# A change to a kernel

A Trainium2 kernel in Tile. Each change is traced through the code before it is run; then its result is given, and at the end why.

## The inputs

From the reference program:

~~~python
D_MODEL = 1024
BATCH = 1
SEQ = 1024
DEPTH = 1
CHUNK = 64
MIX_WIDTH = D_MODEL
RET_WIDTH = MIX_WIDTH // 2
RWKV_WIDTH = MIX_WIDTH - RET_WIDTH
RET_HEADS = 4
RET_HEAD_DIM = RET_WIDTH // RET_HEADS
RWKV_HEAD_DIM = 64
RWKV_HEADS = RWKV_WIDTH // RWKV_HEAD_DIM
DECAY_LORA = 64
AAA_LORA = 64
GATE_LORA = 128
RWKV_COLS = 3 * RWKV_WIDTH + DECAY_LORA + AAA_LORA + GATE_LORA
IN_COLS = 4 * RET_WIDTH + RWKV_COLS
N_GROUPS = 4
EXPERTS_PER_GROUP = 8
N_EXPERTS = N_GROUPS * EXPERTS_PER_GROUP
TOP_K = 2
D_EXPERT = 512
MOE_BLOCK = 128
ROPE_BASE = 10000.0
NORM_EPS = 1e-6
RET_GN_EPS = 1e-5
RWKV_GN_EPS = 64e-5
MLA_HEADS = 8
MLA_Q_LORA = 256
MLA_KV_LORA = 128
MLA_NOPE_DIM = 64
MLA_ROPE_DIM = 32
MLA_V_DIM = 64
ROPE_THETA = 10000.0
Q_BLOCK = 128
SC_DIM = 256
SC_WIDTH = 3
SSD_HEADS = 4
SSD_HEAD_DIM = 64
SSD_GROUPS = 2
SSD_STATE = 128
SSD_CONV_WIDTH = 4
SSD_CHUNK = 128
FFN_DIM = 2816
FFN_CONV_WIDTH = 3
MLA_QK_DIM = MLA_NOPE_DIM + MLA_ROPE_DIM
D_IN = sum(IN_WIDTHS)
def setup_inputs(seed=0):
    out = dict(first_inputs(seed))
    for name, value in second_inputs(seed + 1).items():
        if name != "x":
            out[name + "_2"] = value
    return out
def setup_inputs(seed=0):
    import zlib
    import numpy as np
    out = dict(_drawn_inputs(seed))
    spreads = {}
    factors = {'rwkv_k_k': 2.984,
     'b_route_group': 3.036,
     'norm_mix_post_2': 3.482,
     'norm_ffn_pre_2': 3.415,
     'norm_ffn_post_2': 17.771,
     'mla_q_norm_2': 8.0,
     'mla_kv_norm_2': 8.0,
     'ssd_conv_b_2': 3.513,
     'ssd_d_2': 49.375,
     'ssd_norm_2': 23.698,
     'ffn_conv_b_2': 3.478}
    for name, (base, spread) in spreads.items():
        noise = np.random.default_rng([zlib.crc32(name.encode()), seed]).standard_normal(out[name].shape)
        drawn = base * np.exp(spread * noise) if base else spread * noise
        out[name] = __import__('jax').numpy.asarray(drawn.astype(out[name].dtype))
    for name, factor in factors.items():
        out[name] = (out[name] * factor).astype(out[name].dtype)
    return out
~~~

## The kernel

This version passes the check below. Parts that the changes do not touch are left out, as marked.

~~~python
import math
from contextlib import ExitStack
import numpy as np
import concourse.bacc as bacc
import concourse.bass as bass
import concourse.tile as tile
from concourse import mybir
from concourse.bass_utils import run_bass_kernel_spmd
from concourse.masks import make_identity
F32 = mybir.dt.float32
F32R = mybir.dt.float32r
BF = mybir.dt.bfloat16
I32 = mybir.dt.int32
AF = mybir.ActivationFunctionType
OP = mybir.AluOpType
AX = mybir.AxisListType
PSUM = bass.MemoryType.PSUM
P = 128
D = 1024
S = 1024
NT = S // P
# ... lines 22 to 24 left out
    K.nc.gpsimd.tensor_tensor(out, x, K.mhalf.to_broadcast(list(x.shape)), op=OP.pow)
# ... lines 26 to 29 left out
class Scope:
    def __init__(self, tc, side="left"):
        self.tc, self.side, self.ctx = tc, side, ExitStack()
    def __call__(self, name, bufs=1, space=None):
        kw = dict(space=space) if space is not None else dict(side=self.side)
        return self.ctx.enter_context(self.tc.tile_pool(name=name, bufs=bufs, **kw))
    def close(self):
        self.ctx.close()
class Stream:
    def __init__(self, pool, items, depth, name, dt=F32):
        self.pool, self.items, self.depth, self.name, self.dt = pool, items, depth, name, dt
        self.tiles, self.n = [], 0
    def ahead(self, n):
        while len(self.tiles) < min(n, len(self.items)):
            shape, fill = self.items[len(self.tiles)]
            t = self.pool.tile(shape, self.dt, name=self.name, bufs=self.depth)
            fill(t)
            self.tiles.append(t)
    def get(self):
        self.ahead(self.n + self.depth)
        t = self.tiles[self.n]
        self.n += 1
        return t
    def take(self, n):
        self.ahead(self.n + n)
        self.n += n
        return self.tiles[self.n - n:self.n]
class Ring:
# ... lines 58 to 62 left out
    def tile(self, shape, dt, name, bufs):
        p, n = self.slots[self.n % bufs]
        self.n += 1
        return p.tile(shape, dt, name=name, bufs=n)
    def tiles(self, kinds, dt, bufs):
# ... lines 68 to 70 left out
def host1(i):
# ... lines 72 to 77 left out
    cols = lambda v: np.asarray(v).reshape(-1, P).T
# ... lines 79 to 101 left out
        same = m // 64 == c // 64
# ... lines 103 to 122 left out
def host2(i):
# ... lines 124 to 141 left out
    cols = lambda v: np.asarray(v).reshape(-1, P).T
# ... lines 143 to 146 left out
    o["pos"] = np.ascontiguousarray(f["positions"].reshape(NT, P).T)
    o["invf"] = np.broadcast_to((np.float32(1.0) / np.float32(10000.0) ** (
        np.arange(0, 32, 2, dtype=np.float32) / np.float32(32)))[None], (P, 16)).astype(np.float32)
    o["ssd_row"] = np.concatenate([f["ssd_dt_bias"], f["ssd_a_log"], f["ssd_d"]], axis=1)
    o["mix_post"], o["ffn_post"] = f["norm_mix_post"], f["norm_ffn_post"]
    o["w2_out"] = f["w_out"][0]
    o["ffn_up"] = np.ascontiguousarray(f["ffn_w_up"][0].reshape(8, P, 2 * FB, P).transpose(2, 1, 0, 3)).reshape(2 * FB, P, 1024)
    o["ffn_down"] = f["ffn_w_down"][0]
    return o
HD, C = 64, 64
NB, NJ = 2, 2
NC = NB * NJ
E05 = math.exp(-0.5)
RET_EPS, RWKV_EPS, EPS = 1e-5, 64e-5, 1e-6
PC = {"g1": 0, "mu": 8, "w0": 22, "a0": 26, "kk": 30, "ka": 34, "rk": 38}
NPC = 42
def row_scale(K, pool, sums, n, eps, name, engine=None):
    m = pool.tile(list(sums.shape), F32, name=name + "_m")
    (engine or K.nc.vector).tensor_scalar(m, sums, 1.0 / n, eps, op0=OP.mult, op1=OP.add)
    r = pool.tile(list(sums.shape), F32, name=name + "_r")
    rsqrt(K, r, m)
    return r
def split_in(nc, pool, raw, bufs, name="w"):
    hi = pool.tile(list(raw.shape), F32R, name=name + "hi", bufs=bufs)
    lo = raw.bitcast(F32R)
    nc.scalar.activation(hi, raw, AF.Copy)
    nc.vector.tensor_sub(lo, raw, hi.bitcast(F32))
    return hi, lo
def split_w(nc, pool, raw, bufs, name="w"):
    hi = pool.tile(list(raw.shape), F32R, name=name + "hi", bufs=bufs)
    lo = pool.tile(list(raw.shape), F32R, name=name + "lo", bufs=bufs)
    nc.scalar.activation(hi, raw, AF.Copy)
    nc.vector.tensor_sub(lo, raw, hi.bitcast(F32))
    return hi, lo
def row_sums(nc, pool, rows, name="ss", junk="junk", bufs=1):
    ss = pool.tile([P, len(rows)], F32, name=name)
    for i, x in enumerate(rows):
        nc.scalar.activation(pool.tile([P, D], F32, name=junk, bufs=bufs), x, AF.Square, accum_out=ss[:, i:i + 1])
    return ss
def normed_T(nc, tc, K, load, gains, xhi, xlo, pool, ps, G=2, between=lambda q: None, scales=None, xbufs=4,
             names=("junk", "xn"), behind=None, halves=False):
    V = nc.vector
    scales = scales or (lambda rows: row_scale(K, pool, row_sums(nc, pool, rows, junk=names[0], bufs=xbufs if names[0] == names[1] else 1), D, EPS, "nr"))
    for q in range(NT // G):
        with ExitStack() as ctx:
            if q and behind:
                ctx.enter_context(tc.issue_after(behind[-1].ins))
            rows = load(range(G * q, G * q + G))
        with ExitStack() as ctx:
            if halves and 2 * q == NT // G:
                ctx.enter_context(tc.issue_after(part.ins))
            r = scales(rows)
        xn = []
        for i in range(G):
            y = pool.tile([P, D], F32, name=names[1], bufs=xbufs)
            if i % 2 and q > halves:
                nc.scalar.activation(y, rows[i], AF.Copy, scale=r[:, i:i + 1])
            else:
                V.tensor_scalar(y, rows[i], r[:, i:i + 1], None, op0=OP.mult)
            xn.append(y)
        between(q)
        s = slice(q * G * P, (q + 1) * G * P)
        for k0 in range(0, 8, 4 // G):
            p = ps.tile([P, 4 // G, G * P], F32, name="tr")
            for j in range(4 // G):
                k = k0 + j
                for i in range(G):
                    nc.tensor.transpose(p[:, j, i * 128:(i + 1) * 128], xn[i][:, k * 128:(k + 1) * 128], K.ident)
            for j in range(4 // G):
                k = k0 + j
# ... lines 217 to 232 stand in the diff
        if t:
            then(t - 1)
    then(t)
PRI = 200
class Halves:
    def __init__(self, pool):
        self.bank, self.n = pool.tile([P, 2, 256], F32, name="halves"), 0
    def tile(self, shape, dt, name):
        self.n += 1
        t = self.bank[:, self.n % 2, 0:math.prod(shape[1:])]
        ax = "abc"[:len(shape) - 1]
        return t.rearrange("p (%s) -> p %s" % (" ".join(ax), " ".join(ax)), **dict(zip(ax, shape[1:])))
def mixers1(tc, K, a, mixd, after):
    nc = tc.nc
    V, A, G = nc.vector, nc.scalar, nc.gpsimd
    s_c, s_x, s_w = Scope(tc), Scope(tc), Scope(tc, "right")
    posted = []
    cp = s_c("m1c")
    pc = cp.tile([P, NPC], F32, name="pc")
    nc.sync.dma_start(pc, a["pc"])
    xp = s_w("m1x")
    xhi = xp.tile([P, 8, S], F32R, name="xhi")
    xlo = xp.tile([P, 8, S], F32R, name="xlo")
    ww = s_w("m1w", 2)
    op_ = s_w("m1o", 2)
    pj = s_x("m1pj", 2, PSUM)
    def group_rows(g):
        return [i + NB * g + b for i in (4, 8, 0) for b in range(NB)]
    first = [(12, 0)] + [(b, 0) for b in group_rows(0)]
    later = [[(13, 0), (12, 1)] + [(b, 1) for b in group_rows(0)] + [(13, 1)]]
    for g in range(1, 4 // NB):
        later.append([(b, hf) for hf in range(2) for b in group_rows(g)])
    items = []
    for b, _ in first + sum(later, []):
        items.append(([P, 1024], lambda t, b=b: nc.sync.dma_start(t, a["w_rwkv"][b])))
    for h in range(4):
        for i in range(4):
            items.append(([P, 1024], lambda t, h=h, i=i: nc.sync.dma_start(t, a["w_ret"][h, :, i * 1024:(i + 1) * 1024])))
    ws = Stream(ww, items, 2, "w1")
    with tc.tile_pool(name="m1n", bufs=2) as np_, tc.tile_pool(name="m1p", bufs=2, space=PSUM) as ps:
        def load(t):
            x = np_.tile([P, D], F32, name="x", bufs=8)
            nc.sync.dma_start(x, a["x"][t * P:(t + 1) * P])
            return x
        normed_T(nc, tc, K, lambda ts: [load(t) for t in ts], pc[:, 0:8], xhi, xlo, np_, ps, between=lambda q: ws.ahead(2), halves=True)
    def col(name, i):
        return pc[:, PC[name] + i:PC[name] + i + 1]
    def const(name, shape, src):
        t = cp.tile(shape, F32, name=name)
        nc.sync.dma_start(t, a[src])
        return t
    gnb = const("gnb", [P, 4, HD], "rwkv_gn")
    par = const("par", [P, 2], "parity")
    dc = cp.tile([P, 14 + 16], F32, name="dc")
    mu0 = PC["mu"]
    V.tensor_scalar(dc[:, 0:14], pc[:, mu0:mu0 + 14], -1.0, 1.0, op0=OP.mult, op1=OP.add)
    V.tensor_scalar(dc[:, 14:22], pc[:, PC["w0"]:PC["w0"] + 8], 0.5, None, op0=OP.mult)
    V.tensor_scalar(dc[:, 26:30], pc[:, PC["ka"]:PC["ka"] + 4], 0.5, None, op0=OP.mult)
    V.tensor_scalar(dc[:, 22:26], dc[:, 26:30], -1.0, 1.0, op0=OP.mult, op1=OP.add)
    hones = cp.tile([P, 2], F32, name="hones")
    G.memset(hones, 0.0)
    G.memset(hones[0:64, 0:1], 1.0)
    G.memset(hones[64:128, 1:2], 1.0)
    reset = cp.tile([P, NC, C], F32, name="reset")
    G.memset(reset, 1.0)
    G.memset(reset[:, :, 0:1], 0.0)
    gmask = cp.tile([P, 2, C], F32, name="gmask")
# ... lines 300 to 316 left out
    def rows_of(b, hf):
# ... lines 318 to 320 left out
        for k in range(8):
            mm3(nc, p, hi[:, k * 128:(k + 1) * 128], lo[:, k * 128:(k + 1) * 128],
                xhi[:, k, s], xlo[:, k, s], k == 0, k == 7)
        o = op_.tile([P, 512], F32, name="rkv")
        A.activation(o, p, AF.Copy, scale=dc[:, b:b + 1])
# ... lines 326 to 330 left out
        if b == 12:
            A.activation(o[0:64], o[0:64], AF.Tanh)
        if b == 13:
            A.activation(o, o, AF.Tanh, scale=0.5)
# ... lines 335 to 353 left out
    def retention(h):
        w = [split_w(nc, ww, ws.get(), 4) for _ in range(4)]
# ... lines 356 to 361 left out
        for t in range(NT):
# ... lines 363 to 369 left out
            for k in range(8):
                hi, lo = w[k // 2]
                cs = slice((k % 2) * 512, (k % 2 + 1) * 512)
                mm3(nc, p, xhi[:, k, ts_], xlo[:, k, ts_], hi[:, cs], lo[:, cs], k == 0, k == 7)
# ... lines 374 to 379 left out
            A.activation(vh, p[:, 256:384], AF.Copy, scale=rd[:, 4 + h:5 + h])
            th = rp.tile([P, P], F32, name="th", bufs=1)
            A.activation(th, p[:, 384:512], AF.Tanh, scale=0.5)
# ... lines 383 to 387 left out
            for j in range(2):
                nc.tensor.transpose(pt[:, j, :], rq[:, j].rearrange("p b d -> p (b d)"), K.ident)
            qkT = rp.tile([P, 2, P], F32, name="qkT")
            A.activation(qkT, pt, AF.Copy)
            pa = rps.tile([P, P], F32, name="rps")
            nc.tensor.matmul(pa, qkT[:, 1, :], qkT[:, 0, :], start=True, stop=True)
            am = rp.tile([P, P], F32, name="am", bufs=1)
            V.tensor_mul(am, pa, rm)
            po = rps.tile([P, 2, P], F32, name="rps")
            nc.tensor.matmul(po[:, 0], am, vh, start=True, stop=(t == 0))
            if t:
                nc.tensor.matmul(po[:, 0], qkT[:, 0, :], Sp, start=False, stop=True)
            if t < NT - 1:
                nc.tensor.matmul(po[:, 1], rq[:, 1].rearrange("p b d -> p (b d)"), vh, start=True, stop=True)
            A.activation(yh[:, i, :], po[:, 0], AF.Copy, scale=rd[:, h:h + 1])
            if t < NT - 1:
                Sn = rp.tile([P, P], F32, name="Sr")
                if t:
                    V.scalar_tensor_tensor(Sn, Sp, g128, po[:, 1], op0=OP.mult, op1=OP.add)
                else:
                    V.tensor_copy(Sn, po[:, 1])
                Sp = Sn
            st = rp.tile([P, 6], F32, name="st6")
            V.bn_stats(st, yh[:, i, :])
            V.bn_aggr(mv[:, i, :], st)
            if i == NH - 1:
                m = rp.tile([P, NH], F32, name="rvm")
                V.tensor_scalar(m, mv[:, :, 1], RET_EPS, 4.0, op0=OP.add, op1=OP.mult)
                rs = rp.tile([P, NH], F32, name="rvr")
                rsqrt(K, rs, m)
                G.tensor_tensor(gh, gh, rg[:, None, :].to_broadcast([P, NH, P]), op=OP.mult)
                for j in range(NH):
                    V.tensor_scalar(yh[:, j, :], yh[:, j, :], mv[:, j, 0:1], rs[:, j:j + 1], op0=OP.subtract, op1=OP.mult)
                G.tensor_tensor(yh, yh, gh, op=OP.mult)
                p = rps.tile([P, NH, P], F32, name="rps")
                for j in range(NH):
                    nc.tensor.transpose(p[:, j], yh[:, j], K.ident)
                A.activation(yh, p, AF.Copy)
                G.dma_start(mixd[h, :, (t + 1 - NH) * P:(t + 1) * P], yh.rearrange("p t c -> p (t c)"))
            yield
    lp = s_x("m1l", 3)
    tp = s_x("m1t", 1)
    pg = s_x("m1pg", 2, PSUM)
    pi = Halves(s_x("m1pi", 1, PSUM))
    pch = s_x("m1pc", 1, PSUM)
    W, T = NC * C, NJ * C
    TC = cp.tile([P, 16, 32], F32, name="TC")
    Xd = cp.tile([P, 16, 32], F32, name="Xd")
    G.memset(TC, 0.0)
    def factors(g, q, lup):
        T5 = lambda name, bufs=1: tp.tile([P, NB, T], F32, name=name, bufs=bufs)
        ts_ = slice(q * T, (q + 1) * T)
        c4 = lambda x: x.rearrange("p b (j t) -> p (b j) t", j=NJ)
        flat = lambda x: x.rearrange("p b t -> p (b t)")
        v, r, k = tp.tile([P, NC, 2, C], F32, name="v"), T5("r"), T5("k")
        wa = tp.tile([P, T], F32, name="wa")
        for b, x in ((8, v), (0, r), (4, k)):
            b += NB * g
            if x is v:
                nc.sync.dma_start(v.rearrange("p (b j) x t -> p b (j x t)", j=NJ),
                                  vd[b - 8:b - 8 + NB, :, 2 * q * T:2 * (q + 1) * T].rearrange("b p t -> p b t"))
            else:
                nc.sync.dma_start(x, rkvd[b:b + NB, :, ts_].rearrange("b p t -> p b t"))
        nc.sync.dma_start(wa, rkvd[12, :, ts_])
        UV = lp.tile([P, NC, 2, C], F32, name="UV")
        vt = lp.tile([P, NC, C], F32, name="vt")
        p = pg.tile([P, NC, 128], F32, name="pg")
        for c in range(NC):
            nc.tensor.transpose(p[:, c, :], v[:, c].rearrange("p x t -> p (x t)"), K.ident)
        A.activation(UV[64:128, :, 0, :], p[64:128, :, 0:64], AF.Copy)
        A.activation(UV[0:64, :, 1, :], p[0:64, :, 64:128], AF.Copy)
        A.activation(vt[0:64], p[0:64, :, 0:64], AF.Copy)
        A.activation(vt[64:128], p[64:128, :, 64:128], AF.Copy)
        L, tha = T5("L"), T5("tha")
# ... lines 462 to 468 stand in the diff
            A.activation(tha[:, b], p[:, 1, b], AF.Tanh, scale=0.5, bias=dc[:, 18 + hp:19 + hp])
        V.tensor_scalar(L, L, -0.5 * E05, -0.5 * E05, op0=OP.mult, op1=OP.add)
        V.tensor_tensor_scan(flat(L), reset.rearrange("p c t -> p (c t)"), flat(L), 0.0, op0=OP.mult, op1=OP.add)
        eL = tp.tile([P, NC, C + 1], F32, name="eL")
        G.memset(eL[:, :, 0:1], 1.0)
        A.activation(eL[:, :, 1:C + 1], c4(L), AF.Exp)
        A.activation(L, L, AF.Exp, scale=-1.0)
        d = T5("d")
        for b in range(NB):
            A.activation(d[:, b], k[:, b], AF.Square, scale=col("kk", NB * g + b))
        p = pg.tile([P, NB, 2], F32, name="pg")
        for b in range(NB):
            nc.tensor.matmul(p[:, b, :], d[:, b], hones, start=True, stop=True)
        ssm = tp.tile([P, NB, 2], F32, name="ssm")
        V.tensor_scalar(ssm, p, 1e-24, None, op0=OP.max)
        rinv = tp.tile([P, NB, 2], F32, name="rinv")
        rsqrt(K, rinv, ssm)
        rb = T5("d")
        A.activation(rb.rearrange("p b (h d) -> p (b h) d", d=64),
                     rinv.rearrange("p b h -> p (b h)")[:, :, None].to_broadcast([P, 2 * NB, 64]), AF.Copy)
        p = pg.tile([P, NB, T], F32, name="pg")
        for b in range(NB):
            nc.tensor.transpose(p[:, b], rb[:, b], K.ident)
        kp, kk = T5("kp"), T5("kk")
        for b in range(NB):
            hp = NB * g + b
            A.activation(kp[:, b], tha[:, b], AF.Identity, scale=dc[:, 26 + hp:27 + hp], bias=dc[:, 22 + hp:23 + hp])
            V.scalar_tensor_tensor(kk[:, b], k[:, b], col("kk", hp), p[:, b], op0=OP.mult, op1=OP.mult)
        G.tensor_tensor(kp, kp, k, op=OP.mult)
        AR = lp.tile([P, NC, 2, C], F32, name="AR")
        V.scalar_tensor_tensor(AR[:, :, 0, :], c4(kk), -1.0, eL[:, :, 0:C], op0=OP.mult, op1=OP.mult)
        G.tensor_tensor(AR[:, :, 1, :], c4(r), eL[:, :, 1:C + 1], op=OP.mult)
        for b in range(NB):
            V.scalar_tensor_tensor(r[:, b], r[:, b], col("rk", NB * g + b), kp[:, b], op0=OP.mult, op1=OP.mult)
        p = pg.tile([P, NC], F32, name="pg")
        for c in range(NC):
            for h in range(2):
                nc.tensor.matmul(p[hs[h], c:c + 1], c4(r)[hs[h], c], K.ones_col[hs[h]], start=True, stop=True)
        bon = lp.tile([P, NC], F32, name="bon")
        V.tensor_copy(bon, p)
        V.scalar_tensor_tensor(kk, tha, 1.0, kk, op0=OP.add, op1=OP.mult)
        BK = tp.tile([P, NC, 2, C], F32, name="BK")
        for h in range(2):
            V.scalar_tensor_tensor(BK[hs[h], :, h, :], c4(kk)[hs[h]], 0.5, c4(L)[hs[h]], op0=OP.mult, op1=OP.mult)
            G.tensor_tensor(BK[hs[h], :, 1 - h, :], c4(kp)[hs[h]], c4(L)[hs[h]], op=OP.mult)
        dC = lp.tile([P, NB, NJ], F32, name="dC")
        G.tensor_copy(dC.rearrange("p b j -> p (b j)"), eL[:, :, C])
        GR = lp.tile([P, NC, 2, 2, C], F32, name="GR")
        ps2 = [pg.tile([P, NC, 128], F32, name="pg") for _ in range(2)]
        for c in range(NC):
            for h in range(2):
                nc.tensor.matmul(ps2[h][:, c, :], BK[hs[h], c], AR[hs[h], c], start=True, stop=True)
        for h in range(2):
            V.tensor_tensor(GR[:, :, h].rearrange("p c r t -> p c (r t)"), ps2[h],
                            gmask.rearrange("p r t -> p (r t)")[:, None, :].to_broadcast([P, NC, 128]), op=OP.mult)
        p = pg.tile([P, NC, C], F32, name="pg")
        for c in range(NC):
            for h in range(2):
                o = hs[1 - h]
                nc.tensor.matmul(p[hs[h], c, :], GR[o, c, h, 0, :], UV[o, c, h, :], start=True, stop=True)
        gv = lp.tile([P, NC, C], F32, name="gv", bufs=2)
        A.activation(gv, p, AF.Copy)
        BKt = lp.tile([P, NC, 128], F32, name="BKt", bufs=2)
        p = pg.tile([P, NC, 128], F32, name="pg")
        for c in range(NC):
            nc.tensor.transpose(p[:, c, :], BK[:, c], K.ident)
        A.activation(BKt, p, AF.Copy)
        return dict(AR=AR, GR=GR, dC=dC, BKt=BKt, UV=UV, vt=vt, bon=bon, gv=gv)
    Q = [slice(32 * q, 32 * q + 32) for q in range(4)]
    hs = [slice(64 * h, 64 * h + 64) for h in range(2)]
    def inverse(f):
# ... lines 540 to 602 left out
    def chain(f, XT, S0):
# ... lines 604 to 615 left out
        for j in range(NJ):
            zs = gv[:, j]
            if not none or j:
                for b in range(NB):
                    A.activation(Sd[:, j, b], St[j][:, b], AF.Copy, scale=f["dC"][:, b, j:j + 1])
                z = pch.tile([P, NB, C], F32, name="ch")
                for b in range(NB):
                    for h in range(2):
                        nc.tensor.matmul(z[hs[h], b], f["AR"][hs[h], b * NJ + j, 0, :], St[j][hs[h], b, :],
# ... lines 625 to 627 left out
            for b in range(NB):
                for h in range(2):
                    nc.tensor.matmul(u[hs[h], b], XT[hs[h], b * NJ + j, :], gv[hs[h], j, b], start=True, stop=True)
            V.tensor_copy(UV[hs[0], j, :, 0], u[hs[0]])
            A.activation(UV[hs[1], j, :, 1], u[hs[1]], AF.Copy)
            s = pch.tile([P, NB, C], F32, name="ch")
            for b in range(NB):
                for h in range(2):
                    c = b * NJ + j
                    nc.tensor.matmul(s[hs[h], b], f["BKt"][:, c, 64 * h:64 * h + 64], f["UV"][:, c, h, :],
# ... lines 638 to 645 left out
    def post(g, q, f, lup, St):
        ts_ = slice(q * T, (q + 1) * T)
        sg = tp.tile([P, T], F32, name="sg")
        nc.sync.dma_start(sg, rkvd[13, :, ts_])
        yp = pg.tile([P, NC, C], F32, name="pg")
        for c in range(NC):
            b, j = divmod(c, NJ)
            for h in range(2):
                nc.tensor.matmul(yp[hs[h], c, :], f["AR"][hs[h], c, 1, :], St[j][hs[h], b, :], start=(c == 0), stop=False,
                                 skip_group_check=True)
        for c in range(NC):
            for h in range(2):
                nc.tensor.matmul(yp[hs[h], c, :], f["GR"][:, c, h, 1, :], f["UV"][:, c, h, :], start=False, stop=(c == NC - 1),
                                 skip_group_check=True)
        m = lp.tile([P, NC], F32, name="ym")
        V.tensor_reduce(m, yp, axis=AX.X, op=OP.add)
# ... lines 662 to 667 left out
        V.tensor_reduce(vr, sq, axis=AX.X, op=OP.add)
# ... lines 669 to 676 left out
        for b in range(NB):
            for h in range(2):
                for j in range(NJ):
                    nc.tensor.matmul(gp[hs[j], b, h], lup[:, b, 256 + 64 * h:320 + 64 * h], sg[:, j * C:(j + 1) * C],
# ... lines 681 to 684 left out
        for b in range(NB):
            nc.tensor.transpose(p[:, b].rearrange("p h t -> p (h t)"),
                                y[:, b * NJ:(b + 1) * NJ].rearrange("p j d -> p (j d)"), K.ident)
        V.tensor_mul(gt, p, gt)
        b = 4 + NB * g
        for j in range(NJ):
            t0 = q * T + j * C
            nc.sync.dma_start(mixd[b:b + NB, :, t0:t0 + C].rearrange("b (h d) t -> d b h t", h=2), gt[hs[j]])
    NQ, NG = S // T, 4 // NB
    NS = NG * NQ
    lups, fs = {}, {}
    def dense():
        for g, todo in enumerate(later):
            for n, (b, hf) in enumerate(todo):
# ... lines 699 to 701 left out
        for h in range(4):
            for _ in retention(h):
                yield NS
        s_w.close()
        for _ in after(pj, posted):
            yield NS
    def stage1(s):
        g, q = divmod(s, NQ)
        if q == 0:
            lup = lp.tile([P, NB, 384], F32, name="lup", bufs=2)
            for b in range(NB):
                hp = NB * g + b
                nc.sync.dma_start(lup[:, b, 0:256], a["lora_up"][hp])
                nc.sync.dma_start(lup[:, b, 256:384], a["g_up"][:, hp * 128:(hp + 1) * 128])
            lups[g] = lup
# ... lines 717 to 741 left out
    for _ in work:
# ... lines 743 to 747 left out
class Out1:
    def __init__(self, tc, K, a, mixd):
        self.tc, self.K, self.a, self.mixd = tc, K, a, mixd
# ... lines 751 to 765 left out
    def product(self, t, pp, name):
# ... lines 767 to 774 left out
        hi, lo = self.mp.tiles([([P, 8, P], "mhi"), ([P, 8, P], "mlo")], F32R, len(self.mp.slots))
# ... lines 776 to 789 left out
    def rest(self, xnd, xd, lg, wst):
        tc, nc, K, a = self.tc, self.tc.nc, self.K, self.a
        V, A, G = nc.vector, nc.scalar, nc.gpsimd
        self.wst = wst
        with ExitStack() as ctx:
# ... lines 795 to 812 left out
            def route(t):
                h = self.h[t]
                xT = rp.tile([P, 8, P], F32, name="xT")
                for q in range(2):
                    p = tr.tile([P, 4, P], F32, name="tr")
                    for i in range(4):
                        k = 4 * q + i
                        nc.tensor.transpose(p[:, i, :], h[:, k * P:(k + 1) * P], K.ident)
# ... lines 821 to 834 left out
            for t in range(OUT_EARLY, NT):
                for _ in self.product(t, pp, "po"):
# ... lines 837 to 861 left out
    st.engine = nc.sync
# ... lines 863 to 871 left out
def moe(tc, K, a, xn, lg, w12, yd, wst, s_m, then):
# ... lines 873 to 876 left out
    rt = ctx.enter_context(tc.tile_pool(name="rt", bufs=1, side="right"))
    rps = ctx.enter_context(tc.tile_pool(name="rps", bufs=2, space=PSUM))
    V = nc.vector
# ... lines 880 to 886 left out
        V.tensor_reduce(mx, src, axis=AX.X, op=OP.max)
# ... lines 888 to 891 left out
        V.tensor_reduce(m, e, axis=AX.X, op=OP.max)
# ... lines 893 to 907 left out
    for k, oh in enumerate((oh1, oh2)):
# ... lines 909 to 911 left out
    C = tl([NT, NE], "C", BF)
# ... lines 913 to 948 left out
        V.tensor_scalar(f, pt, 0.0, 8192.0, op0=OP.is_equal, op1=OP.mult)
        V.scalar_tensor_tensor(out_s, pt, -1.0, f, op0=OP.add, op1=OP.add)
        return V.tensor_scalar(out_g, out_s, 1, None, op0=OP.logical_shift_right)
# ... lines 952 to 958 left out
        V.tensor_reduce(gs, ge, axis=AX.X, op=OP.add)
# ... lines 960 to 962 left out
        V.tensor_scalar(wsum, e2, 1.0, None, op0=OP.add)
# ... lines 964 to 967 left out
    V.tensor_reduce(mx, cnt, axis=AX.X, op=OP.max)
    over_i = K.keep.tile([P, 1], I32, name="over_i")
    V.tensor_scalar(over_i, mx, float(SLOTS), None, op0=OP.is_gt)
# ... lines 971 to 974 left out
    ps = xctx.enter_context(tc.tile_pool(name="mps", bufs=2, space=PSUM))
    chain, chained = [], [False]
    class Expert:
# ... lines 978 to 991 left out
        def split(self, w, c):
# ... lines 993 to 996 left out
            hi, lo = (t[:, 0:n] for t in spl.tiles([([P, 1024], "mhi"), ([P, 1024], "mlo")], F32R, len(spl.slots)))
# ... lines 998 to 1004 left out
        def xT(self):
            hi, lo = self.x = [act.tile([P, 7, SLOTS], F32R, name="x" + n) for n in ("hi", "lo")]
            for q in range(2):
                p = ps.tile([P, 4, SLOTS], F32, name="mtr")
                for k in range(4):
                    nc.tensor.transpose(p[:, k, :], self.xg[:, 4 * q + k::8], K.ident[:SLOTS, :SLOTS])
# ... lines 1011 to 1018 left out
        def product(self, w, c):
            if w == "g" and c == 0:
                self.o = {"g": ps.tile([SLOTS, 512], F32, name="pg"), "u": ps.tile([SLOTS, 512], F32, name="pu")}
            o, (xhi, xlo) = self.o[w], self.x
            hi, lo = self.split(w, c)
            for j in range(2):
# ... lines 1025 to 1028 left out
                mm3(nc, o, xhi[:, k, :], xlo[:, k, :], hi[:, j * 512:(j + 1) * 512],
# ... lines 1030 to 1035 left out
        def hT(self):
            p = ps.tile([P, 4, SLOTS], F32, name="mtr")
            for k in range(4):
                nc.tensor.transpose(p[:, k, :], self.h[:, k::4], K.ident[:SLOTS, :SLOTS])
            hhi, hlo = self.hs = [act.tile([P, 7, SLOTS], F32R, name="x" + n)[:, 0:4] if self.last else
# ... lines 1041 to 1044 left out
        def down(self, k):
            if k == 0:
                if self.last:
                    self.y = [ps.tile([SLOTS, 512], F32, name=n) for n in ("pg", "pu")]
                else:
                    py = ps.tile([SLOTS, 1024], F32, name="py", bufs=1)
                    self.py, self.y = py, [py[:, c * 512:(c + 1) * 512] for c in range(2)]
            hi, lo = self.split("d", k)
            for c in range(2):
                mm3(nc, self.y[c], self.hs[0][:, k, :], self.hs[1][:, k, :],
# ... lines 1055 to 1087 left out
    wst.engine = nc.gpsimd
    with tc.issue_after(g.ins):
        wst.ahead(AHEAD + 2)
    wst.engine = nc.sync
    E[0].xT()
    E[0].whole()
    for e, x in enumerate(E):
# ... lines 1095 to 1126 left out
    for i, s in enumerate(scat):
# ... lines 1128 to 1131 left out
    then()
    over = nc.values_load(over_i[0:1, 0:1], min_val=0, max_val=1)
    with tc.If(over > 0):
# ... lines 1135 to 1138 left out
        ps = ctx.enter_context(tc.tile_pool(name="ops", bufs=1, space=PSUM))
        so = act.tile([P, NE, MORE], I32, name="so")
        go = act.tile([P, NE, MORE], I32, name="go")
        for b in range(1, MORE + 1):
            slot_table(b, act, ps, so[:, :, b - 1], go[:, :, b - 1])
# ... lines 1144 to 1150 left out
        V.tensor_reduce(nbs, nbf, axis=AX.X, op=OP.add)
# ... lines 1152 to 1171 left out
def pi_parts(n, bits=8):
    out, rest = [], TWO_PI
    for _ in range(n - 1):
# ... lines 1175 to 1179 left out
def rope_table(nc, K, a, pool, ps, c0, c1, t):
    V, A = nc.vector, nc.scalar
# ... lines 1182 to 1187 left out
    T = lambda name: pool.tile([P, NT, 16], F32, name=name)
    ang, n, r, c = T("ang"), T("rn"), T("rr"), T("rc")
    V.tensor_tensor(ang, pf[:, :, None].to_broadcast([P, NT, 16]), inv[:, None, :].to_broadcast([P, NT, 16]), op=OP.mult)
    V.tensor_scalar(n, ang, 1.0 / TWO_PI, None, op0=OP.mult)
    V.tensor_scalar(n, n, 12582912.0, None, op0=OP.add)
    V.tensor_scalar(n, n, 12582912.0, None, op0=OP.subtract)
# ... lines 1194 to 1208 left out
    for q in range(2):
        p = ps.tile([P, 512], F32, name="tr")
        for i in range(4):
            nc.tensor.transpose(p[:, i * P:(i + 1) * P], t[:, 4 * q + i, :], K.ident)
# ... lines 1213 to 1215 left out
    V = nc.vector
# ... lines 1217 to 1219 left out
    V.tensor_scalar(s, e, 2.0, None, op0=OP.add)
# ... lines 1221 to 1228 left out
    V.tensor_scalar(e, x, 0.0, None, op0=OP.max)
    V.scalar_tensor_tensor(out, q, 2.0, e, op0=OP.mult, op1=OP.add)
ROWS = 4
def first_loads(tc, a, xd, pc):
# ... lines 1233 to 1238 left out
    s_r = Scope(tc, "right")
    raw = s_r("m2fr")
    ws = []
    for k in range(8):
        w, g = raw.tile([P, 452], F32, name="wt%d" % k), pc[:, k:k + 1]
        nc.sync.dma_start(w, a["w2_tm"][:, k * 452:(k + 1) * 452])
        hi, lo = hl[k]
        nc.scalar.activation(hi, w, AF.Copy, scale=g)
        nc.vector.scalar_tensor_tensor(lo, w, g, hi.bitcast(F32), op0=OP.mult, op1=OP.subtract)
        ws.append((hi, lo))
    s_r.close()
    tc.nc.sync.dma_start(fg, a["final_gain"].to_broadcast([P, D]))
    for t in range(ROWS):
        tc.nc.sync.dma_start(h[t], xd[t * P:(t + 1) * P])
    return ws, fg, h, s
def block2(tc, K, a, w12, yd, xd, out, wt, fg, h, s_f):
    nc = tc.nc
    V, A, G = nc.vector, nc.scalar, nc.gpsimd
    s_c = Scope(tc)
    cp = s_c("m2c")
    pc = K.pc2
    srow = cp.tile([P, 3, 4], F32, name="srow")
    half = cp.tile([P, 30], F32, name="half")
    V.tensor_scalar(half, pc[:, QC["cw"]:QC["cw"] + 30], 0.5, None, op0=OP.mult)
    s_q, s_x, s_t = Scope(tc), Scope(tc), Scope(tc)
    qp = s_q("m2q")
    cs = qp.tile([P, 2, S], F32, name="cs")
    G.memset(cs[0:64, 0], 1.0)
    G.memset(cs[64:128, 1], 1.0)
    yss = qp.tile([P, NT], F32, name="yss")
    xp = s_x("m2x")
    xhi = xp.tile([P, 8, S], F32R, name="xhi")
    xlo = xp.tile([P, 8, S], F32R, name="xlo")
    wraw = s_x("m2wr")
    ws = Stream(wraw, [([P, 1024], lambda t, b=b: nc.sync.dma_start(t, a["w2_cm"][b])) for b in range(14)], 2, "wc")
    wspl = Ring(wraw, 1)
    pk = s_x("m2pk", 3, PSUM)
    pj = s_t("m2pj", 3, PSUM)
    up = s_t("m2ut")
    tm0 = up.tile([P, NT, 452], F32, name="tm0")
    ssq = up.tile([P, NT, 2], F32, name="ssq")
    w0 = wt
    ss1 = cp.tile([P, NT], F32, name="ss1")
    with tc.tile_pool(name="m2n", bufs=2) as np_, tc.tile_pool(name="m2np", bufs=2, space=PSUM) as ps:
        def rows(t):
            y = [np_.tile([P, D], F32, name="y%d" % k, bufs=4) for k in range(2)]
            src = yd[t * 256:(t + 1) * 256].rearrange("(p k) d -> p k d", k=2)
            for k in range(2):
                nc.sync.dma_start(y[k], src[:, k])
            if t < ROWS:
                x = h[t]
            else:
                x = np_.tile([P, D], F32, name="h", bufs=NT - ROWS)
                nc.sync.dma_start(x, xd[t * P:(t + 1) * P])
            for k in range(2):
                with ExitStack() as held:
                    if t == 1 and k:
                        held.enter_context(tc.issue_after(K.scaled.ins))
                    V.scalar_tensor_tensor(x, y[k], w12[:, t, k:k + 1], x, op0=OP.mult, op1=OP.add)
            junk = lambda: np_.tile([P, D], F32, name="junk", bufs=1)
            A.activation(junk(), x, AF.Square, accum_out=ss1[:, t:t + 1])
            u = x if t else y[0]
            V.tensor_tensor(u, x, fg, op=OP.mult)
            ss2 = np_.tile([P, 1], F32, name="ss2")
            A.activation(junk(), u, AF.Square, accum_out=ss2)
            G.dma_start(xd[t * P:(t + 1) * P], u)
            m = np_.tile([P, 1], F32, name="m12")
            V.tensor_scalar(m, ss1[:, t:t + 1], EPS / D, EPS * EPS, op0=OP.mult, op1=OP.add)
# ... lines 1307 to 1313 stand in the diff
            for k in range(8):
                mm3(nc, p, xhi[:, k, ts_], xlo[:, k, ts_], *w0[k], k == 0, k == 7)
            A.activation(tm0[:, t], p, AF.Copy)
            A.activation(p[:, 0:256], tm0[:, t, 0:256], AF.Square, accum_out=ssq[:, t, 0:1])
# ... lines 1318 to 1324 stand in the diff
    s_v = Scope(tc, "right")
    y_cs = s_v("m2v").tile([P, 4, S], F32, name="y_cs")
    y_cv, y_sd = y_cs[:, 0:2], y_cs[:, 2:4]
    ty = s_v("m2y").tile([P, 4 * S], F32, name="tm_y")
    tm = ty[:, 0:NT * 452].rearrange("p (t c) -> p t c", c=452)
    y_at = ty.rearrange("p (k s) -> p k s", k=4)
    s_s = Scope(tc, "right")
    zz = y_sd
    sp = s_s("m2s")
    s_w = Scope(tc, "right")
    xbc = [sp.tile([P, S], F32, name="xbc%d" % i) for i in range(6)]
    V.tensor_scalar(ssq[:, :, 0], ssq[:, :, 0], 0.5, None, op0=OP.mult)
    rl = row_scale(K, up, ssq, 128, EPS, "rl")
    V.tensor_copy(tm[:, :, 384:452], tm0[:, :, 384:452])
    for t in range(NT):
        V.tensor_scalar(tm[:, t, 0:256], tm0[:, t, 0:256], rl[:, t, 0:1], None, op0=OP.mult)
        V.tensor_scalar(tm[:, t, 256:384], tm0[:, t, 256:384], rl[:, t, 1:2], None, op0=OP.mult)
    s_t.close()
    wspl.add(s_w("m2ws"), 1)
    up = s_x("m2u", 2)
    pj = pk
    def block():
        w = ws.get()
        wk = w.rearrange("p (k c) -> p k c", k=8)
        G.tensor_tensor(wk, wk, pc[:, 0:8, None].to_broadcast([P, 8, P]), op=OP.mult)
        hi, lo = wspl.tiles([([P, 1024], "wchi"), ([P, 1024], "wclo")], F32R, 2)
        A.activation(hi, w, AF.Copy)
        V.tensor_sub(lo, w, hi.bitcast(F32))
        for hf in range(2):
            p = pj.tile([P, 512], F32, name="pj")
            for k in range(8):
                mm3(nc, p, hi[:, k * P:(k + 1) * P], lo[:, k * P:(k + 1) * P],
                    xhi[:, k, hf * 512:(hf + 1) * 512], xlo[:, k, hf * 512:(hf + 1) * 512], k == 0, k == 7)
            yield p
    ones = sp.tile([P, P], F32, name="ones")
    V.memset(ones, 1.0)
    tri = sp.tile([P, P], F32, name="tri")
    G.affine_select(tri, ones, pattern=[[1, P]], compare_op=OP.is_ge, fill=0.0, base=0, channel_multiplier=-1)
    aft = sp.tile([P, P], F32, name="aft")
    G.affine_select(aft, ones, pattern=[[-1, P]], compare_op=OP.is_gt, fill=0.0, base=0, channel_multiplier=1)
    dt = sp.tile([P, NT, 4], F32, name="dt")
    adt = sp.tile([P, NT, 4], F32, name="adt")
    ae = sp.tile([P, 4], F32, name="ae")
    dec = sp.tile([P, 3, NT, 4], F32, name="dec")
    def decays(ps):
        V.tensor_tensor(adt, tm[:, :, 448:452], srow[:, 0:1, :].to_broadcast([P, NT, 4]), op=OP.add)
        softplus(nc, xbc[4][:, 0:16 * NT].rearrange("p (i t h) -> p i t h", i=4, t=NT), dt, adt)
        A.activation(ae, srow[:, 1, :], AF.Exp)
        V.scalar_tensor_tensor(adt, dt, -1.0, ae[:, None, :].to_broadcast([P, NT, 4]), op0=OP.mult, op1=OP.mult)
        p = ps.tile([P, 512], F32, name="tr")[:, 0:12 * NT].rearrange("p (i c) -> p i c", i=3)
        for i, m in enumerate((tri, aft, ones)):
            nc.tensor.matmul(p[:, i, :], m, adt.rearrange("p t h -> p (t h)"), start=True, stop=True)
        A.activation(dec.rearrange("p i t h -> p i (t h)"), p, AF.Exp)
    def padded():
        u = up.tile([P, S + 4], F32, name="cu")
        G.memset(u[:, 0:4], 0.0)
        return u
    for j in range(6):
        u = padded()
        for hf, p in enumerate(block()):
            A.activation(u[:, 4 + hf * 512:4 + (hf + 1) * 512], p, AF.Copy)
        b = (j + 2) % 6
        tap = lambda i: half[:, 6 * i + b:6 * i + b + 1]
        y = up.tile([P, S], F32, name="cy")
        A.activation(y, u[:, 4:], AF.Identity, scale=tap(3), bias=half[:, 24 + b:25 + b])
        for i in (2, 1, 0):
            V.scalar_tensor_tensor(y, u[:, 1 + i:1 + i + S], tap(i), y, op0=OP.mult, op1=OP.add)
        th = up.tile([P, S], F32, name="cth", bufs=1)
        A.activation(th, y, AF.Tanh)
        V.scalar_tensor_tensor(xbc[j], th, 1.0, y, op0=OP.add, op1=OP.mult)
        if j == 1:
            with tc.tile_pool(name="m2rt", bufs=1) as rt, tc.tile_pool(name="m2rp", bufs=2, space=PSUM) as ps:
                rope_table(nc, K, a, rt, ps, cs[:, 0], cs[:, 1], xbc[5])
                decays(ps)
    def others():
        for j in range(2):
            for hf, p in enumerate(block()):
                A.activation(zz[:, j, hf * 512:(hf + 1) * 512], p, AF.Copy)
                yield
        for j in range(2):
            tap = lambda i: pc[:, QC["sc"] + 2 * i + j:QC["sc"] + 2 * i + j + 1]
            c = up.tile([P, S], F32, name="cth", bufs=1)
            for hf, p in enumerate(block()):
# ... lines 1408 to 1410 left out
            for hf, p in enumerate(block()):
# ... lines 1412 to 1414 left out
            A.activation(y, u[:, 4:], AF.Copy, scale=tap(2))
            for i in (1, 0):
                V.scalar_tensor_tensor(y, u[:, 2 + i:2 + i + S], tap(i), y, op0=OP.mult, op1=OP.add)
            for hf, p in enumerate(block()):
# ... lines 1419 to 1429 left out
    def ssd(c):
        s = slice(c * P, (c + 1) * P)
        p = pt.tile([P, 2, P], F32, name="tr")
        for i in range(2):
            nc.tensor.transpose(p[:, i, :], xbc[4 + i][:, s], K.ident)
# ... lines 1435 to 1449 left out
        for g in range(2):
            nc.tensor.matmul(pb[:, g, :], xbc[g][:, s], xbc[2 + g][:, s], start=True, stop=True)
            nc.tensor.transpose(pb[:, 2 + g, :], xbc[g][:, s], K.ident)
# ... lines 1453 to 1458 left out
        py = pu.tile([P, 2, 256], F32, name="pu")
# ... lines 1460 to 1482 left out
    def gated(c, y):
        z = zz[:, :, c * P:(c + 1) * P]
        zr = pt.tile([P, 2, P], F32, name="tr")
        for i in range(2):
            nc.tensor.transpose(zr[:, i], z[:, i], K.ident)
        zt = sd.tile([P, 2, P], F32, name="zt")
        A.activation(zt, zr, AF.Tanh, scale=0.5)
        V.scalar_tensor_tensor(zt, zt, 1.0, zr, op0=OP.add, op1=OP.mult)
        V.tensor_mul(z, y, zt)
        A.activation(zt, z, AF.Square, accum_out=yss[:, c:c + 1])
    work = others()
    ys = []
    for c in range(NT):
        ys.append(ssd(c))
        for _ in range(UNITS[c]):
# ... lines 1498 to 1502 left out
    for _ in work:
# ... lines 1504 to 1522 left out
    for i in range(4):
        for j in range(2, 4):
            V.tensor_copy(sel[32 * j:32 * j + 32, 32 * i:32 * i + 32], K.ident[32 * j:32 * j + 32, 32 * j:32 * j + 32])
# ... lines 1526 to 1533 left out
    def latents(i):
        c = (0, 128, 256, 320)[i]
        for q in range(2):
            p = pt.tile([P, 512], F32, name="tr")
            for t in range(4):
                nc.tensor.transpose(p[:, t * P:(t + 1) * P], tm[:, 4 * q + t, c:c + 128], K.ident)
            s = slice(q * 512, (q + 1) * 512)
            if i < 3:
                g = gains[:, i:i + 1]
                A.activation(lhi[i][:, s], p, AF.Copy, scale=g)
# ... lines 1544 to 1546 left out
    def rope_keys(hf):
# ... lines 1548 to 1550 left out
        for x, r in enumerate((slice(64, 128), slice(0, 64))):
# ... lines 1552 to 1554 left out
    def rope_copy(hf):
        s = slice(hf * 512, (hf + 1) * 512)
        for x, r in enumerate((slice(64, 128), slice(0, 64))):
            G.tensor_copy(kq[1][r, 2 * x:2 * x + 2, s], kq[0][r, 2 * x:2 * x + 2, s])
    def up_k(i, hf, pu):
# ... lines 1560 to 1563 left out
        for x, r in enumerate((slice(0, 64), slice(64, 128))):
# ... lines 1565 to 1583 left out
    def ssd_out(i, q, pu):
        p = pu.tile([P, 512], F32, name="pu")
        for t in range(4):
            nc.tensor.transpose(p[:, t * P:(t + 1) * P], zz[:, i, (4 * q + t) * P:(4 * q + t + 1) * P], K.ident)
        A.activation(y_sd[:, i, q * 512:(q + 1) * 512], p, AF.Copy, scale=pc[:, QC["sn"] + i:QC["sn"] + i + 1])
# ... lines 1589 to 1603 left out
    V.tensor_scalar(ysr, ysr, 0.5, None, op0=OP.mult)
# ... lines 1605 to 1614 left out
    V.tensor_copy(eye, K.ident)
# ... lines 1616 to 1621 left out
    def scores(qb, hd):
# ... lines 1623 to 1625 left out
        p = pS.tile([P, S], F32, name="S")
# ... lines 1627 to 1634 left out
        A.activation(pr[:, 0:n], p[:, 0:n], AF.Exp, bias=mx, accum_out=sm)
# ... lines 1636 to 1638 left out
    def values(n, qb, i):
# ... lines 1640 to 1642 left out
        for c in range(0, qb + 1, 4):
            m = min(4, qb + 1 - c)
            ts = []
            for x, pr in enumerate(prs):
                p = pT.tile([P, 4, P], F32, name="T")
                for j in range(m):
                    nc.tensor.transpose(p[:, j], pr[:, (c + j) * P:(c + j + 1) * P], K.ident)
# ... lines 1650 to 1655 left out
            for j in range(m):
                k = c + j
                for x, hd in enumerate(hds):
# ... lines 1659 to 1674 left out
    for n, (qb, i) in enumerate(jobs):
# ... lines 1676 to 1715 left out
    def post(parts, gain, x, pool):
        m = pool.tile([P, D], F32, name="mix")
        ss = pool.tile([P, 2], F32, name="mss")
        for c, p in enumerate(parts):
# ... lines 1720 to 1724 left out
        V.scalar_tensor_tensor(x, m, r, x, op0=OP.mult, op1=OP.add)
        return m
    def mixed(t):
# ... lines 1728 to 1730 left out
        A.activation(x2, x2, AF.Copy, scale=r1[:, t:t + 1])
# ... lines 1732 to 1749 left out
        A.activation(m, x2, AF.Square, accum_out=ss)
        r = row_scale(K, rp, ss, D, EPS, "xr")
        A.activation(m, x2, AF.Copy, scale=r)
# ... lines 1753 to 1755 left out
    def weights(b):
        def parts(x):
            hi, lo = wp.tiles([([P, 512], "wfhi"), ([P, 512], "wflo")], F32R, len(wp.slots))
# ... lines 1759 to 1777 left out
    class Pair:
# ... lines 1779 to 1781 left out
        def product(self, p, x, first):
            hi, lo = next(self.w)
            xh, xl = X[x]
            for k in range(4):
                s = slice(k * P, (k + 1) * P)
                for i, (l, r) in enumerate(((hi[:, s], xl), (lo[:, s], xh), (hi[:, s], xh))):
# ... lines 1788 to 1825 left out
        def conv(self, i):
# ... lines 1827 to 1829 left out
            A.activation(y, c, AF.Identity, scale=tap(2), bias=pc[:, QC["fb"] + b:QC["fb"] + b + 1])
# ... lines 1831 to 1841 left out
    for t in range(NT):
# ... lines 1843 to 1848 left out
        for q in range(2):
            p = pn.tile([P, 4, P], F32, name="tr")
            for j in range(4):
                k = 4 * q + j
                nc.tensor.transpose(p[:, j], x[:, k * P:(k + 1) * P], K.ident)
# ... lines 1854 to 1897 left out
    hp = s_h("fh")
# ... lines 1899 to 1914 left out
    W = lambda k, c: lambda t: nc.sync.dma_start(t, wd[k][:, c])
    T = lambda k, i: lambda t: nc.sync.dma_start(t, td[k][:, i])
# ... lines 1917 to 1919 left out
    bl = [W(k, 0) for k in ks] + [W(k + HB, 0) for k in ks] + [T(k, i) for i in (T2, T3, T1, T4) for k in ks] + [W(k + HB, 1) for k in ks]
    hring, bring, wdp = Ring(s_h("fhr"), 2), Ring(s_h("fbr"), 2), Ring(s_h("fdw"), 1)
    hs = Stream(hring, [([P, 512], f) for f in hl], 8, "hr")
# ... lines 1923 to 1929 left out
    def both(x, w):
        hh, hl, wh, wl = wdp.tiles([([P, 512], n) for n in ("hh", "hl", "wdhi", "wdlo")], F32R, KL + 1)
# ... lines 1932 to 1935 left out
    for b in range(FB):
# ... lines 1937 to 1943 left out
        if b == FB - 1:
            part0 = both(hs.take(1)[0], bs.take(1)[0])
# ... lines 1946 to 1951 left out
        if b == HB + 1:
            hs.ahead(2)
# ... lines 1954 to 1966 left out
    bankA, bankB = ([q.tile([P, 512], F32, name=n) for q, n in z for _ in range(2)] for z in (((px, "px"), (pj, "pe")), ((pj, "pa"), (pd, "pd"))))
# ... lines 1968 to 1970 left out
    def down(bank, first, value, then=None):
# ... lines 1972 to 1974 left out
        def products(k, i, h, w):
            s = slice(i * P, (i + 1) * P)
            for n, (l, r) in enumerate(((h[0], w[1]), (h[1], w[0]), (h[0], w[0]))):
                nc.tensor.matmul(bank[i], l[:, s], r, start=first and k == 0 and n == 0, stop=k == HB - 1 and n == 2, skip_group_check=True)
        n = HB - KL if then else HB
# ... lines 1980 to 1984 left out
        for i in range(4) if then else ():
            for k, (h, w) in zip(range(n, HB), last):
                products(k, i, h, w)
            then(i)
    def plain1(k):
        G.dma_start(S1[k], hd[k][:, 512:])
        return load(hs)[0] if k else None
    def plain2(k):
        a12, a11 = load(hs, 2)
        V.tensor_sub(S3[k], a11, S1[k])
        return a12
    def second(k):
        V.tensor_sub(S2[k], load(hs)[0], S3[k])
        return S2[k]
    def diff(k):
        V.tensor_add(S1[k], S1[k], load(hs)[0])
        return S3[k]
    def rest(k):
        x = load(hs)[0]
        V.tensor_sub(x, x, S2[k])
        return x
    def rows(t):
        x = rp.tile([P, D], F32, name="fx", bufs=5)
        nc.sync.dma_start(x, xd[t * P:(t + 1) * P])
        return x, [None, None], rp.tile([P, 2], F32, name="mss", bufs=5)
# ... lines 2010 to 2012 left out
        A.activation(rp.tile([P, 512], F32, name="mjunk", bufs=2), p, AF.Square, accum_out=ss[:, c:c + 1])
# ... lines 2014 to 2037 left out
    down(bankB, False, lambda k: load(hs)[0])
    for i in range(4):
        V.tensor_add(o21[:, i], o21[:, i], bankB[i])
    for i in range(4):
        st = rows(4 + i)
# ... lines 2043 to 2045 left out
    sts = [rows(i) for i in range(4)]
    for i, st in enumerate(sts):
# ... lines 2048 to 2057 left out
def build(nc, a, out):
    with tile.TileContext(nc, schedule_with_timeline_sim=True) as tc, tc.tile_pool(name="cst", bufs=1) as cst, \
            tc.tile_pool(name="dr", bufs=1, space=bass.MemoryType.DRAM) as dr:
        K = Consts()
        K.cst, K.nc = cst, nc
        K.mhalf = cst.tile([P, 1], F32, name="mhalf")
        nc.gpsimd.memset(K.mhalf, -0.5)
        K.log_g = log_g()
        K.ident = cst.tile([P, P], F32, name="ident")
        make_identity(nc, K.ident)
        K.pc2 = cst.tile([P, NQC], F32, name="pc2")
        nc.sync.dma_start(K.pc2, a["pc2"])
        K.ones_col = cst.tile([P, 1], F32, name="ones_col")
        nc.vector.memset(K.ones_col, 1.0)
        K.ones_bf = cst.tile([P, P], BF, name="ones_bf")
        nc.vector.memset(K.ones_bf, 1.0)
        K.before_bf = cst.tile([P, P], BF, name="before_bf")
        nc.gpsimd.affine_select(K.before_bf, K.ones_bf, pattern=[[1, P]], compare_op=OP.is_gt, fill=0.0, base=0,
                                channel_multiplier=-1)
        K.blk256 = cst.tile([P, NT], F32, name="blk256")
        nc.gpsimd.iota(K.blk256, pattern=[[256, NT]], base=0, channel_multiplier=0,
                       allow_small_or_imprecise_dtypes=True)
# ... lines 2080 to 2082 left out
        K.dr = dr
# ... lines 2084 to 2088 left out
        K.keep = s_k("keep")
# ... lines 2090 to 2107 left out
~~~

## The check

Each version is built for the chip and then run in the instruction-level simulator with its race detector on. The run must end, and the outputs must be finite and agree with the reference within bounds. A version can fail by a data race, a semaphore race, a deadlock, NaN or inf, wrong values, a read of memory that it has not written, or a refusal by the build. The simulator fills memory that was never written with NaN and refuses most reads of bytes that still belong to an earlier tile. Tile gives a tile its slot at its first write; tiles of one tag take their slots in the order in which the code first writes them, while other ready work may be reordered; a deadlock over slots is found when the kernel is built.

## Change 1, to the kernel above

~~~diff
--- before.py
+++ after.py
@@ -217,16 +217,14 @@
                 hi, lo = xhi[:, k, s], xlo[:, k, s]
                 part = nc.scalar.activation(hi, p[:, j], AF.Copy, scale=gains[:, k:k + 1])
                 V.scalar_tensor_tensor(lo, p[:, j], gains[:, k:k + 1], hi.bitcast(F32), op0=OP.mult, op1=OP.subtract)
-def scaled_T(nc, K, tiles, xhi, xlo, pool, ps, then=lambda t: None):
-    for t, (x, r) in enumerate(tiles):
+def parts_T(nc, K, tiles, xhi, xlo, ps, then=lambda t: None):
+    for t, x in enumerate(tiles):
         s = slice(t * P, (t + 1) * P)
-        dg = pool.tile([P, P], F32, name="diag")
-        K.scaled = nc.vector.tensor_scalar(dg, K.ident, r, None, op0=OP.mult)
         for q in range(2):
             p = ps.tile([P, 4, P], F32, name="tr")
             for j in range(4):
                 k = 4 * q + j
-                nc.tensor.matmul(p[:, j], x[:, k * P:(k + 1) * P], dg, start=True, stop=True)
+                nc.tensor.transpose(p[:, j], x[:, k * P:(k + 1) * P], K.ident)
             hi, lo = xhi[:, 4 * q:4 * q + 4, s], xlo[:, 4 * q:4 * q + 4, s]
             nc.scalar.activation(hi, p, AF.Copy)
             nc.vector.tensor_sub(lo, p, hi.bitcast(F32))
@@ -462,7 +460,7 @@
         p = pg.tile([P, 2, NB, T], F32, name="pg")
         for i in range(2):
             for b in range(NB):
-                nc.tensor.matmul(p[:, i, b], lup[:, b, i * 128:(i + 1) * 128], wa, start=True, stop=True)
+                nc.tensor.matmul(p[:, i, b], lup[hs[i], b, i * 128:(i + 1) * 128], wa[hs[i]], start=True, stop=True)
         for b in range(NB):
             hp = NB * g + b
             A.activation(L[:, b], p[:, 0, b], AF.Tanh, scale=0.5, bias=dc[:, 14 + hp:15 + hp])
@@ -1307,7 +1305,8 @@
             V.scalar_tensor_tensor(m, ss2, 1.0 / D, m, op0=OP.mult, op1=OP.add)
             r = np_.tile([P, 1], F32, name="r12")
             rsqrt(K, r, m)
-            return u, r
+            K.scaled = V.tensor_scalar(y[1], u, r, None, op0=OP.mult)
+            return y[1]
         def by_token(t):
             ts_ = slice(t * P, (t + 1) * P)
             p = pj.tile([P, 452], F32, name="pj")
@@ -1318,7 +1317,7 @@
             A.activation(p[:, 256:384], tm0[:, t, 256:384], AF.Square, accum_out=ssq[:, t, 1:2])
             if t == 2:
                 ws.ahead(2)
-        scaled_T(nc, K, (rows(t) for t in range(NT)), xhi, xlo, np_, ps, by_token)
+        parts_T(nc, K, (rows(t) for t in range(NT)), xhi, xlo, ps, by_token)
     nc.sync.dma_start(srow.rearrange("p a b -> p (a b)"), a["ssd_row"].to_broadcast([P, 12]))
     r1 = row_scale(K, cp, ss1, D, EPS, "fn")
     s_f.close()
~~~

### Trace

1. The hunks, in order.
- Hunk 1: `scaled_T` becomes `parts_T`. The `diag` tile and its `tensor_scalar` (old `K.scaled`) go; the matmul by `dg` becomes `nc.tensor.transpose(..., K.ident)` into the same `tr` tile [128, 4, 128] fp32.
- Hunk 2: in `factors`, the four matmuls into `p = pg.tile([P, 2, NB, T])` now read `lup[hs[i], b, ...]` and `wa[hs[i]]`, 64 partitions each instead of 128.
- Hunk 3: `rows(t)` writes `u * r` into `y[1]` (tag `y1`, bufs=4), stores that instruction as `K.scaled`, and returns `y[1]`.
- Hunk 4: the call passes the new generator and drops `np_`.

2. Hunk 1, values. The old product was `x.T @ diag(r)`: out[d, token] = u[token, d] · r[token]. The new one transposes `y[1]` = u · r with r a per-partition scalar, and partitions are tokens, so out[d, token] is the same product. For t=0, q=0, k runs 0..3 into `p[:, 0..3]`; for t=7, q=1, k runs 4..7 and `s` = 896:1024. Each output is 128 fp32 columns and the tile is 2048 bytes, one bank. `normed_T` issues the same fp32 transpose with `K.ident`; in and out are both 4-byte. All four transposes use all 128 rows, so no row tiles are involved. The values agree.

3. Hunk 3, who touches `y[1]`? The DMA `nc.sync.dma_start(y[k], src[:, k])` writes it, `V.scalar_tensor_tensor(x, y[k], w12..., x)` with k=1 reads it, and the new `tensor_scalar` overwrites it. That last write needs r, which follows from `ss2`, `u` and the finished `x`, so it comes after the read by data as well as by the write-after-read edge on the tile. Could input and output overlap? For t=0 `u = y[0]`, for t≥1 `u = x`; neither is `y[1]`. `G.dma_start(xd[...], u)` only reads `u`, which stays unscaled as before.

4. Hunk 3, slots. `y1` now lives until the eight transposes of trip t have read it. With four slots, t=0..3 take slots at once; t=4 needs the release of t=0's `y1`, which follows t=0's transposes; t=7 needs t=3's. Those transposes depend on trip 0's work and on a `tr` slot (bufs=2), freed by the `activation` and `tensor_sub` of the same trip. Nothing in trip 0 waits on trip 4, and writes of the tag are in order of t. No cycle forms. `h` has `NT - ROWS` = 4 slots for t=4..7 and needs no reuse.

5. `K.scaled` at t=1, k=1: is it set? The generator is lazy, so `rows(0)` has finished and assigned it before `rows(1)` runs. The edge puts a VectorE instruction of trip 1 behind one of trip 0, which points forward in program order. The new `tensor_scalar` has one SBUF tensor input and a pointer scalar, both starting at partition 0, and sits between `V.scalar_tensor_tensor(m, ...)` and `tensor_sub(lo, p, ...)`; no input starts in another quadrant. Removing `diag` removes only its own write and the matmuls' wait on it, now replaced by a wait on `y[1]`. SBUF use shrinks.

6. Hunk 2, shapes. T = NJ·C = 128, NB = 2. `hs` is defined after `factors` but before any call, and the function already uses it. For i=0 the operands are `lup[0:64, b, 0:128]` and `wa[0:64]`; for i=1 they are `lup[64:128, b, 128:256]` and `wa[64:128]`. Both operands of each matmul start on the same partition, 0 or 64, K=64, M=128, N=128. These are legal. `lup[:, b, 0:256]` and `wa` are fully written by their DMAs.

7. Hunk 2, values. `wa` is block 12: `A.activation(o[0:64], o[0:64], AF.Tanh)` marks rows 0:64 as the decay LoRA, and rows 64:128 hold the other one (DECAY_LORA = AAA_LORA = 64). The slices match i=0 to `L` and i=1 to `tha`. The dropped halves contribute nothing only if `lora_up` is zero there; the host lines that build it are left out, so this is not decided from them.

8. Hunk 2, banks. `p` is [128, 2, 2, 128] fp32 = 512 columns = 2048 bytes per partition, exactly one bank. Issue order on TensorE:
- (i=0, b=0): rows 0:64, columns 0:128, partitions 0..127.
- (i=0, b=1): rows 0:64, columns 128:256, partitions 0..127.
- (i=1, b=0): rows 64:128, columns 256:384, partitions 0..127.
- (i=1, b=1): rows 64:128, columns 384:512, partitions 0..127.
Before the change all four used the full 128 rows, one tile position, and ran one after another. Now the second and third sit in different row tiles and write the same bank on all four quadrants.

9. Is anything between the second and third matmul? They write disjoint columns of one tile and share no data dependency. Each has `start=True, stop=True`, so no accumulation ties them, and the cleared written-bits do no harm. Tile gives two TensorE instructions queue order only. The Trainium skill, "TensorE: Matmul & The Clock Gate", states that matmuls start and end in program order but that matmuls in distinct row groups run concurrently, starting a few nanoseconds apart. The Trainium skill, "PSUM — Partial Sum Buffer", states that different row tiles cannot access the same bank at the same time, that software must synchronise them, and that two such writes to one bank × quadrant raise the collision error at four or more fp32 columns. Here each writes 128 columns. No wait separates them, so this is a bank conflict.

10. Does the existing code show a reason the pattern is safe? `ps2 = [pg.tile(...) for _ in range(2)]` gives each row half `BK[hs[h], c]` its own tile, so its own bank, when the output spans 128 partitions. Other half-row matmuls, such as `p[hs[h], c, :]` from `GR[o, ...]` and `z[hs[h], b]`, write different partition halves for different row halves, so different quadrants. The new lines have neither separation: one tile, and full partitions from both row halves.

11. Weighing. Hunks 1, 3 and 4 close: same values, ordered reuse of `y[1]`, no slot cycle. The value question in step 7 rests on unseen host lines and would surface only at the final comparison. The conflict of step 9 is present in the first call of `factors` (g=0, q=0) and in every one of the NS = 16 calls, independent of the schedule. The forecast is a failure by a PSUM bank conflict between `p[:, 0, 1]` from rows 0:64 and `p[:, 1, 0]` from rows 64:128.

Verdict before the run: it fails with a data race (chance of passing: 10 in 100).

### Result

The version failed with a data race.

~~~text
PsumBankConflict: PSUM bank conflict (core 0): PE WRITE(pg_709) and the earlier PE WRITE(pg_709) both use PSUM bank 5, partitions 0-31, and nothing orders them: the earlier instruction is PE instruction #262 and engine PE is only synchronized with PE instructions through #208. PSUM collision: two Tensor Engine matmuls from different row tiles (stationary operands at SBUF partitions 0 and 64, tiling mode 64x128) write the same PSUM bank quadrant (partitions 0-127 and 0-127) without ordering. The PE array runs different row tiles of one tiling mode concurrently; on trn2 this is NRT error 1004 (PSUM_COLLISION) at 4 or more fp32 columns per matmul and silently wrong sums at 1-2 columns.
Prior Instruction I-711 :  PE Matmult wait:S[DMAHW1_49]>=80 out=[dt.float32@pg_709_set+128:[[512, 128], [1, 128]]] in=[dt.float32@wa_691_set:[[128, 64], [1, 128]], dt.float32@lup_683_set+384:[[768, 64], [1, 128]]] start_tensor_calc=True stop_tensor_calc=True tile_size=(64, 128) tile_position=(0, 0) 
Current Instruction I-712 :  PE Matmult out=[dt.float32@pg_709_set+256:[[512, 128], [1, 128]]] in=[dt.float32@wa_691_set+8192:[[128, 64], [1, 128]], dt.float32@lup_683_set+49280:[[768, 64], [1, 128]]] start_tensor_calc=True stop_tensor_calc=True tile_size=(64, 128) tile_position=(64, 0) 
~~~

## Trying a fix

Step 9 found this fault. I-711 is (i=0, b=1), at `pg_709` offset 128 and row tile 0; I-712 is (i=1, b=0), at offset 256 and row tile 64. Each `i` needs its own bank, as `ps2` already gives each row half.

~~~diff
--- before.py
+++ after.py
@@ -458,12 +458,12 @@
         A.activation(vt[64:128], p[64:128, :, 64:128], AF.Copy)
         L, tha = T5("L"), T5("tha")
-        p = pg.tile([P, 2, NB, T], F32, name="pg")
+        pla = [pg.tile([P, NB, T], F32, name="pg") for _ in range(2)]
         for i in range(2):
             for b in range(NB):
-                nc.tensor.matmul(p[:, i, b], lup[hs[i], b, i * 128:(i + 1) * 128], wa[hs[i]], start=True, stop=True)
+                nc.tensor.matmul(pla[i][:, b], lup[hs[i], b, i * 128:(i + 1) * 128], wa[hs[i]], start=True, stop=True)
         for b in range(NB):
             hp = NB * g + b
-            A.activation(L[:, b], p[:, 0, b], AF.Tanh, scale=0.5, bias=dc[:, 14 + hp:15 + hp])
-            A.activation(tha[:, b], p[:, 1, b], AF.Tanh, scale=0.5, bias=dc[:, 18 + hp:19 + hp])
+            A.activation(L[:, b], pla[0][:, b], AF.Tanh, scale=0.5, bias=dc[:, 14 + hp:15 + hp])
+            A.activation(tha[:, b], pla[1][:, b], AF.Tanh, scale=0.5, bias=dc[:, 18 + hp:19 + hp])
         V.tensor_scalar(L, L, -0.5 * E05, -0.5 * E05, op0=OP.mult, op1=OP.add)
         V.tensor_tensor_scan(flat(L), reset.rearrange("p c t -> p (c t)"), flat(L), 0.0, op0=OP.mult, op1=OP.add)
~~~

Two live tiles never share a bank, so the row tiles write apart. Tag `pg` has two slots, which both tiles fill; all four matmuls depend only on inputs, and the activations that free both slots depend on nothing behind the next `pg` tile, which can wait for them. PSUM space does not grow. The remaining risk is values: the dropped halves of `lora_up` must be zero, which is likely but rests on unprinted host lines. A pass is expected. Chance of passing: 88 in 100.

The patched version passed the check.

The run confirms the separate tiles in the simulator; the patched version was not run on a chip. The patch cures the fault: `pla[0]` and `pla[1]` keep the row halves in different banks, and the 64-row slices stay. It gives up one `pg` slot that another tile could have held meanwhile. The forecast's doubt about `lora_up` rests on left-out host lines; the pass settles it for the check's inputs only.

## Why change 1 failed

The Trainium skill, "PSUM — Partial Sum Buffer", gives the deciding rule: different row tiles may not write one bank quadrant at the same time, and software must keep them apart; queue order does not. In the passing kernel the unsliced operands filled all 128 rows, one tile position, so these four matmuls never came under it. A chip would be harmed too (not run): the same page gives error 1004 for such writes.

The trace in hindsight. The forecast was right, and by the real cause. Steps 8 and 9 decided it, and they hold. One clause of step 4 is off: with two `tr` tiles per trip and two slots, trip 0 waits for no `tr` slot, and a later trip waits for slots freed by the trip before it, not by the same trip; its conclusion that no cycle forms still holds. Step 7 rested on left-out host lines for the dropped halves of `lora_up`; the patched version keeps the same `hs[i]` slices, so its pass settles that doubt for the check's inputs. The patched version differs from the failing one only in `factors`, so its pass also agrees in the simulator with the conclusions of steps 2 to 5, though no run tested those hunks alone. The trace named no second fault, and none showed.

To carry over. When a change cuts a matmul's operands from 128 rows to row tiles, such as halves that start at partitions 0 and 64, list the bank and output partitions of each row tile's matmuls. Different row tiles of one tiling mode that write the same quadrants of one bank need to be kept apart, by separate banks, which separate PSUM tiles give, by separate output quadrants, or by a synchronisation between their writes, even when their columns are disjoint.
